# A change to a kernel

A Trainium2 kernel in raw Bass. Each change is traced through the code before it is run; then its result is given, and at the end why.

## The inputs

From the reference program:

~~~python
D_MODEL = 1024
BATCH = 1
SEQ = 512
DEPTH = 2
DEC_BATCH = 8
DEC_SEQ = 8
PAST_LEN = 256
PAGE_SIZE = 128
N_MIXERS = 2
N_A_LAYERS = (DEPTH + 1) // 2
N_B_LAYERS = DEPTH // 2
A_HEADS = 8
A_KDIM = 128
A_VDIM = 256
A_QK_WIDTH = A_HEADS * A_KDIM
A_V_WIDTH = A_HEADS * A_VDIM
A_CHUNK = 32
B_GROUPS = ((128, 1), (512, 4), (2048, 16))
B_HEADS_PER_GROUP = 4
B_HEAD_DIM = 128
B_N_HEADS = len(B_GROUPS) * B_HEADS_PER_GROUP
B_WIDTH = B_N_HEADS * B_HEAD_DIM
B_QBLOCK = 128
ROPE_THETA = 10000.0
EPS = 1e-6
kernel_name = 'hgrn2_dilated_swa_adaln_decode_step'
_drawn_inputs = setup_inputs
def setup_inputs(seed: int = 0) -> dict:
    key = jax.random.key(seed)
    ks = jax.random.split(key, 24)
    nrm = jax.random.normal
    f32 = jnp.float32
    Hg, hd = B_HEADS_PER_GROUP, B_HEAD_DIM
    return {
        'x_prompt': nrm(ks[0], (BATCH, SEQ, D_MODEL), f32),
        'x_sample': nrm(ks[1], (DEC_BATCH, DEC_SEQ, D_MODEL), f32),
        'state_hgrn': 0.5 * nrm(ks[2], (N_A_LAYERS, DEC_BATCH, A_HEADS, A_KDIM, A_VDIM), f32),
        'cache_kv_w128': nrm(ks[3], (N_B_LAYERS, DEC_BATCH, min(128, PAST_LEN), 2, Hg, hd), f32),
        'cache_kv_w512': nrm(ks[4], (N_B_LAYERS, DEC_BATCH, min(512, PAST_LEN), 2, Hg, hd), f32),
        'cache_kv_w2048': nrm(ks[5], (N_B_LAYERS, DEC_BATCH, min(2048, PAST_LEN), 2, Hg, hd), f32),
        'c_prompt': nrm(ks[6], (BATCH, D_MODEL), f32),
        'c_sample': nrm(ks[7], (DEC_BATCH, D_MODEL), f32),
        'norm_w': 1.0 + 0.01 * nrm(ks[8], (DEPTH, D_MODEL), f32),
        'ada_w': 0.5 * D_MODEL ** -0.5 * nrm(ks[9], (DEPTH, D_MODEL, 3 * D_MODEL), f32),
        'ada_b': 0.01 * nrm(ks[10], (DEPTH, 3 * D_MODEL), f32),
        'a_lower_bounds': 0.1 * nrm(ks[11], (DEPTH, A_QK_WIDTH), f32),
        'a_w_in': D_MODEL ** -0.5 * nrm(ks[12], (N_A_LAYERS, D_MODEL, 2 * A_QK_WIDTH + 2 * A_V_WIDTH), f32),
        'a_b_f': 0.1 * nrm(ks[13], (N_A_LAYERS, A_QK_WIDTH), f32),
        'a_g_norm_w': 1.0 + 0.01 * nrm(ks[14], (N_A_LAYERS, A_VDIM), f32),
        'a_w_out': A_V_WIDTH ** -0.5 * nrm(ks[15], (N_A_LAYERS, A_V_WIDTH, D_MODEL), f32),
        'b_w_in': D_MODEL ** -0.5 * nrm(ks[16], (N_B_LAYERS, D_MODEL, 4 * B_WIDTH), f32),
        'b_q_norm_w': 1.0 + 0.01 * nrm(ks[17], (N_B_LAYERS, B_HEAD_DIM), f32),
        'b_k_norm_w': 1.0 + 0.01 * nrm(ks[18], (N_B_LAYERS, B_HEAD_DIM), f32),
        'b_w_out': B_WIDTH ** -0.5 * nrm(ks[19], (N_B_LAYERS, B_WIDTH, D_MODEL), f32),
    }
def setup_inputs(seed=0):
    import zlib
    import numpy as np
    out = dict(_drawn_inputs(seed))
    spreads = {}
    factors = {'cache_kv_w128': 5.913,
     'cache_kv_w512': 8.0,
     'cache_kv_w2048': 8.0,
     'norm_w': 5.781,
     'a_g_norm_w': 8.0,
     'b_q_norm_w': 8.0,
     'b_k_norm_w': 8.0,
     'a_b_f': 3.167}
    for name, (base, spread) in spreads.items():
        noise = np.random.default_rng([zlib.crc32(name.encode()), seed]).standard_normal(out[name].shape)
        drawn = base * np.exp(spread * noise) if base else spread * noise
        out[name] = __import__('jax').numpy.asarray(drawn.astype(out[name].dtype))
    for name, factor in factors.items():
        out[name] = (out[name] * factor).astype(out[name].dtype)
    return out
~~~

## The kernel

This version passes the check below. Parts that the changes do not touch are left out, as marked.

~~~python
from contextlib import ExitStack
import numpy as np
import concourse.bass as bass
from concourse import mybir
F32 = mybir.dt.float32
F32R = mybir.dt.float32r
U8 = mybir.dt.uint8
ALU = mybir.AluOpType
ACT = mybir.ActivationFunctionType
AX_X = mybir.AxisListType.X
P = 128
D = 1024
KD = D // P
TP = 512
DB, DS = 8, 8
TS = DB * DS
T = TP + TS
HT = T // 2
# ... lines 19 to 23 left out
AH, ADK, ADV = 8, 128, 256
QKW, VW = AH * ADK, AH * ADV
CH = TP // P
LEVELS = (1, 2, 4, 8, 16, 32, 64)
MASKED = 5
BL = 32
NB = CH + 1
XS = 8
BH, BHD = 12, 128
# ... lines 33 to 92 left out
class Count:
    def __init__(self, eng, sem):
        self.eng, self.sem, self.n = eng, sem, 0
    def __call__(self, ins):
        self.n += 1
        ins.then_inc(self.sem, 1)
        self.eng.wait_ge(self.sem, self.n)
def program(nc, I, O):
    with ExitStack() as ctx:
        def sb(name, shape, dt=F32, stack=ctx):
            return stack.enter_context(nc.sbuf_tensor(name, shape, dt))
        def sem(name):
            return ctx.enter_context(nc.semaphore(name))
# ... lines 106 to 115 left out
        ident = sb("ident", [P, P])
# ... lines 117 to 130 left out
        PJ = ctx.enter_context(nc.psum_tensor("PJ", [P, 4, 512], F32))
        X = ctx.enter_context(nc.psum_tensor("X", [P, 4, 512], F32))
# ... lines 133 to 147 left out
        ada_done, amp_done = sem("ada_done"), sem("amp_done")
        adr_done, adt_done = sem("adr_done"), sem("adt_done")
        n_sq, n_ms, n_r, n_xr, n_lo = (sem(f"n_{x}") for x in "sq ms r xr lo".split())
        parked, unparked = sem("parked"), sem("unparked")
# ... lines 152 to 157 stand in the diff
        up_ready, up_read, os_ready, os_done = sem("up_ready"), sem("up_read"), sem("os_ready"), sem("os_done")
        ua_ready, ua_read, ub_read = sem("ua_ready"), sem("ua_read"), sem("ub_read")
        orow_ready, orow_done = sem("orow_ready"), sem("orow_done")
        op_ready, sq_done, ms_ready, ms_read, r_done, fin_done = (
            sem(x) for x in "op_ready sq_done ms_ready ms_read r_done fin_done".split())
# ... lines 163 to 206 left out
        FIRST_OUT0 = (("out0", 0, 0), ("out0", 0, 1), ("out0", 1, 0))
        def ada_piece(n):
            used_piece(("ada", n), adaw[n // 24], 0, KD, n % 24 * P, P)
        def ticket_w(h, t):
            return TICKETS * h + t
        def w_piece(h, n):
            if n < 2:
                split_piece(("w", h, n), aw, 0, KD, n * QKW + h * ADK, P, ticket_w(h, n))
            elif n < 4:
                split_piece(("w", h, n), aw, 4 * (n - 2), 4, 2 * QKW + h * ADV, ADV, ticket_w(h, 3))
            else:
                split_piece(("w", h, n), aw, 0, KD, 2 * QKW + VW + h * ADV + (n - 4) * P, P, ticket_w(h, n))
# ... lines 219 to 272 left out
        def split_hi(key):
            act = nc.scalar
            i = split_no[key][0]
            arrived(act, key)
            if i >= SPLITS:
                old = split_keys[i - SPLITS]
                if old[0] == "a" and old[2] in (0, 2, 4, 6):
                    act.wait_ge(half_used, 4 * old[1] + old[2] // 2 + 1)
                else:
                    act.wait_ge(pj_ready, split_no[old][1] + 1)
            n = index[key]
            size = stream[n][2] * stream[n][3]
            act.activation(w_hi[:, i % SPLITS, 0:size], raw[:, n % RAWS, 0:size], ACT.Copy).then_inc(hi_done, 1)
        def split_lo(key):
            dve = nc.vector
            i, n = split_no[key][0], index[key]
            dve.wait_ge(hi_done, i + 1)
            size = stream[n][2] * stream[n][3]
            dve.tensor_tensor(w_lo[:, i % SPLITS, 0:size], raw[:, n % RAWS, 0:size],
                              w_hi[:, i % SPLITS, 0:size].bitcast(F32), ALU.subtract).then_inc(raw_split, 1)
        def wait_read(eng, t):
            eng.wait_ge(pj_read[t % 2], t // 2 + 1)
# ... lines 295 to 302 left out
        def project_T(t, key, ks=range(KD), cut=HT):
            nc.tensor.wait_ge(raw_split, split_no[key][0] + 1)
            s = begin(t) if 0 in ks else t % 2
            wh, wl = parts_of(key)
            for k in ks:
                for i, (a, b) in enumerate(((wh, h_hi), (wh, h_lo), (wl, h_hi))):
                    for e in range(2):
                        n0, n1 = (0, cut) if e == 0 else (cut, T)
                        last = nc.tensor.matmul(PJ[:, 2 * s + e, 0:n1 - n0], a[:, k, :], b[:, k, n0:n1],
                                                start=(k == 0 and i == 0), stop=(k == KD - 1 and i == 2))
            if KD - 1 in ks:
                last.then_inc(pj_ready, 1)
# ... lines 315 to 333 left out
        def low_half(n, src, dst):
            nc.scalar.activation(dst, src[TS:P], ACT.Copy).then_inc(low_out, 1)
# ... lines 336 to 367 left out
        def turn_ada_groups(c):
            nc.tensor.wait_ge(adr_done, c + 1)
            nc.tensor.wait_ge(ada_done, c)
            for q in range(4):
                last = nc.tensor.transpose(ada_banks[c // 11][:, q * P:(q + 1) * P], adr[:, q * P:(q + 1) * P], ident[:])
            last.then_inc(adt_done, 1)
        def read_ada(layer, m0, m1, src):
            nc.vector.tensor_tensor(ada[:, layer, m0:m1, :], src,
                                    adab[:, layer, m0:m1].unsqueeze(2).to_broadcast([P, m1 - m0, NC_]),
                                    ALU.add).then_inc(ada_done, 1)
        def read_ada_chunk(chain, c):
            nc.vector.wait_ge(adt_done, c + 1)
            groups = ada_banks[c // 11].rearrange("p (m q n) -> p m n q", q=4, n=32)
            chain(nc.vector.tensor_reduce(out=adsum[:], in_=groups[:, :, 0:NC_, :], axis=AX_X, op=ALU.add))
            read_ada(c // 6, c % 6 * 4, c % 6 * 4 + 4, adsum[:])
# ... lines 383 to 400 left out
        def second_norm_act(act, chain):
# ... lines 402 to 411 left out
            act.activation(h_hi[:, :, TP:T], xa[:, :, TP:T], ACT.Copy).then_inc(n_hx, 1)
            split_hi(("a", 0, 2))
        def amplify(m):
# ... lines 415 to 418 left out
            dve.tensor_tensor(seqs(xa[:, m, TP:T]), seqs(xT1[:, m, TP:T]),
                              amp[:, m, 1:].unsqueeze(2).to_broadcast([P, DB, DS]), ALU.mult).then_inc(n_xs, 1)
        def second_norm_dve(dve):
# ... lines 422 to 442 left out
            for low_seqs in (h_lo[:, :, TP:T], h_hi[:, :, T:T + TS]):
                ins = dve.tensor_tensor(low_seqs, xa[:, :, TP:T], h_hi[:, :, TP:T].bitcast(F32), ALU.subtract)
            ins.then_inc(n_lo, 1)
# ... lines 446 to 458 left out
        def first_pe(pe):
            pe.wait_ge(s_x[0], 32)
            for k in range(KD):
# ... lines 462 to 468 left out
                pe.transpose(seqs, x_row[0:TS, CH, k * P:(k + 1) * P], ident[0:TS, 0:TS]).then_inc(x_t, 1)
                if k == 3:
                    pe.wait_ge(par_in, 16 * len(PARAMS))
                    pe.transpose(X[:, 2, 0:NPAR], par_rows, ident[0:NPAR, 0:NPAR]).then_inc(par_t, 1)
# ... lines 473 to 512 left out
        def first_act(act, chain):
# ... lines 514 to 529 left out
            for k in range(KD):
# ... lines 531 to 535 left out
                act.activation(h_hi[:, k, 0:T], oz[:, k, :], ACT.Copy).then_inc(n_hx, 1)
# ... lines 537 to 539 left out
        def first_dve(dve, chain):
# ... lines 541 to 546 left out
            def amplitudes(half):
# ... lines 548 to 551 left out
                dve.wait_ge(ada_done, 2 * half + 2)
# ... lines 553 to 618 left out
        eye = sb("eye", [P, BL], stack=st)
# ... lines 620 to 627 left out
        v_ = sb("v_", [P, 2, CH + 1, ADV], stack=st)
        s0 = sb("s0", [P, 2, DB, ADV], stack=st)
        sc = sb("sc", [P, CH, ADV], stack=st)
        kz = sb("kz", [P, 2, ADK], stack=st)
        kr = sb("kr", [P, CH, ADK], stack=st)
        at = sb("at", [P, CH, P], stack=st)
        atd = sb("atd", [P, NB, BL], stack=st)
        atz = sb("atz", [P, 2, BL], stack=st)
        qk = sb("qk", [P, len(LEVELS), T], stack=st)
        dd = sb("dd", [P, 2, T], stack=st)
        kh = sb("kh", [P, T + TS], stack=st)
        sq0 = sb("sq0", [P, 2, T], stack=st)
        os_ = sb("os_", [P, 2, TS], stack=st)
        v_low = sb("v_low", [TS, ADV], stack=st)
        qz = sb("qz", [P, 2, DB, 32], stack=st)
        orow = sb("orow", [P, ADV], stack=st)
# ... lines 644 to 648 left out
        lev_raw = oz_flat[:, 5 * D:5 * D + (MASKED + 1) * BL]
# ... lines 650 to 660 left out
        def pool_scan(pool, h):
            b = h % 2
            pool.wait_ge(dl_done, h + 1)
            wait_read(pool, ticket_w(h, 0))
# ... lines 665 to 667 left out
        def dve_level(dve, h, i):
            b, x = h % 2, XS * h + i
            dve.wait_ge(exp_done, x + 1)
            if i < 7:
# ... lines 672 to 675 left out
                dve.tensor_tensor(o[:, :, 1], blocks(q_[:, b], LEVELS[i])[:, :, 1], e[:, :, 1], ALU.mult).then_inc(lv_done, 1)
            else:
                if h >= 1:
                    dve.wait_ge(kt_ready, h)
                seqs = lambda ap: ap[:, TP:T].unsqueeze(1).to_broadcast([P, 2, TS])
                dve.tensor_tensor(kh[:, 0:TP], k_[:, b, 0:TP], dd[:, x % 2, 0:TP], ALU.mult)
                dve.tensor_tensor(kh[:, TP:].rearrange("p (y t) -> p y t", y=2), seqs(k_[:, b]), seqs(dd[:, x % 2]),
                                  ALU.mult).then_inc(lv_done, 1)
        def act_step(act, chain, h):
            b, g, f = h % 2, h - 1, h - 2
            new, scan, end = h < AH, 0 <= g < AH, 0 <= f
            def ahead(*pieces):
                for n in pieces:
                    hh, p = h + n // 6, n % 6
                    if hh < AH:
                        split_hi(("w", hh, p))
            def z_sigmoid(h, j):
                act.wait_ge(pj_ready, ticket_w(h, 4 + j) + 1)
                act.activation(halves(oz[:, 2 * h + j, :]), pj(j), ACT.Sigmoid).then_inc(z_sig, 1)
            def level_exps(i0, i1):
                for x in range(XS * h + i0, XS * h + i1):
                    n = T if x % XS in (0, 1, 2, 7) else TP
                    act.wait_ge(sub_done, x + 1)
                    act.activation(dd[:, x % 2, 0:n], dd[:, x % 2, 0:n], ACT.Exp).then_inc(exp_done, 1)
            if new:
# ... lines 701 to 703 left out
                act.wait_ge(pj_ready, ticket_w(h, 0) + 1)
                if h >= 2:
                    act.wait_ge(lv_done, XS * (h - 1))
                act.activation(halves(q_[:, b]), pj(0), ACT.Sigmoid).then_inc(q_sig, 1)
                ahead(3)
            if h == AH:
                for key in FIRST_OUT0[0:2]:
                    split_hi(key)
            if end:
                logs_and_exps()
                act.wait_ge(ms_ready, f + 1)
                act.activation(sq0[:, 0, 0:TP], X[:, 0, :], ACT.Ln, bias=eps[:, 0:1], scale=1.0 / ADV)
                act.activation(sq0[:, 0, TP:T], X[:, 1, 0:TS], ACT.Ln, bias=eps[:, 0:1], scale=1.0 / ADV).then_inc(ms_read, 1)
# ... lines 717 to 725 stand in the diff
                act.wait_ge(pj_ready, ticket_w(h, 1) + 1)
                if h >= 1:
                    act.wait_ge(b_done, h)
# ... lines 729 to 735 left out
                level_exps(0, 5 if scan else 6)
                act.wait_ge(pj_ready, ticket_w(h, 2) + 1)
                act.activation(v_[:, b, 0:CH, :].rearrange("p c v -> p (c v)"),
                               PJ[:, 0:2, :].rearrange("p e n -> p (e n)"), ACT.Copy).then_inc(pj_read[0], 1)
# ... lines 740 to 745 stand in the diff
                if g >= 1:
                    act.wait_ge(fin_done, 2 * g)
                act.activation(os_[:], X[:, 2, 384:512].rearrange("p (j t) -> p j t", j=2), ACT.Copy).then_inc(os_done, 1)
            if new:
                level_exps(5 if scan else 6, XS)
            if new:
                act.wait_ge(pj_ready, ticket_w(h, 3) + 1)
                if h:
                    wait_read(act, ticket_w(h - 1, 3))
                low_half(h, PJ[:, 2, 0:ADV], v_low[:])
                act.wait_ge(raw_used, 4 + 4 * h)
                act.activation(adr[:], PJ[:, 3, :], ACT.Copy).then_inc(adr_done, 1)
                ahead(5, 6)
                for j in range(2 if h < AH - 1 else 1):
# ... lines 760 to 766 stand in the diff
                act.wait_ge(ub_read, g + 1)
                act.dma_start(O["hgrn_sample"][0, :, g].rearrange("b k v -> k b v"), s0[:, g % 2]).then_inc(s0_out[g % 2], 16)
                act.wait_ge(op_ready, g + 1)
                chain(act.activation(sq0[:, :, 0:TP], X[:, 2:4, :], ACT.Square))
                act.activation(sq0[:, :, TP:T], os_[:], ACT.Square).then_inc(sq_done, 1)
        def gram_at(i):
            return X[:, i // 3, i % 3 * NB * BL:(i % 3 + 1) * NB * BL].rearrange("p (n t) -> p n t", t=BL)
        def dve_gram(dve, chain, g, group):
            dve.wait_ge(gram_ready, 3 * g + group + 1)
            if group == 0:
                chain(dve.tensor_tensor(atd[:], gram_at(0), eye[:].unsqueeze(1).to_broadcast([P, NB, BL]), ALU.mult))
            if group < 2:
                for i in range(max(3 * group, 1), 3 * group + 3):
                    n = NB if i <= 3 else CH
                    ins = dve.copy_predicated(atd[:, 0:n], lev[:, i - 1, :].unsqueeze(1).to_broadcast([P, n, BL]),
                                              gram_at(i)[:, 0:n])
                    if i % 3 < 2:
                        chain(ins)
# ... lines 785 to 793 stand in the diff
                for i in (6, 7):
                    for s0_, s1_, t0_, t1_ in level_blocks(i):
                        ins = dve.tensor_copy(at[s0_:s1_, :, t0_:t1_], wide_at(i)[s0_:s1_])
            ins.then_inc(gram_read, 1)
            dve.wait_ge(gram_read, 3 * g + group + 1)
        def dve_sub(dve, h, i):
            x = XS * h + i
            if x >= 2:
                dve.wait_ge(lv_done, x - 1)
            d = dd[:, x % 2]
            if i < 7:
                L = LEVELS[i]
                bb, o = blocks(b_[:], L), blocks(d, L)
                last = bb[:, :, 0, L - 1:L].to_broadcast([P, bb.shape[1], L])
                dve.tensor_tensor(o[:, :, 0], last, bb[:, :, 0], ALU.subtract)
                dve.tensor_tensor(o[:, :, 1], bb[:, :, 1], last, ALU.subtract).then_inc(sub_done, 1)
            else:
                for ap, o, n in ((b_[:, 0:TP], d[:, 0:TP], P), (b_[:, TP:T], d[:, TP:T], DS)):
                    bb, oo = (y.rearrange("p (c t) -> p c t", t=n) for y in (ap, o))
                    ins = dve.tensor_tensor(oo, bb[:, :, n - 1:n].to_broadcast([P, bb.shape[1], n]), bb, ALU.subtract)
                ins.then_inc(sub_done, 1)
        def dve_step(dve, chain, h):
            b, g, f = h % 2, h - 1, h - 2
            gb = g % 2
            new, scan, end = h < AH, 0 <= g < AH, 0 <= f
            def ahead(*pieces):
                for n in pieces:
                    hh, p = h + n // 6, n % 6
                    if hh < AH:
                        split_lo(("w", hh, p))
            def z_gate(h, j):
                dve.wait_ge(z_sig, 2 * h + j + 1)
                dve.tensor_tensor(halves(oz[:, 2 * h + j, :]), pj(j), halves(oz[:, 2 * h + j, :]),
                                  ALU.mult).then_inc(pj_read[j], 1)
            if new:
# ... lines 829 to 831 left out
            if h == AH:
                for key in FIRST_OUT0[0:2]:
                    split_lo(key)
            if h > AH:
                oz_lo(4, 13)
            if end:
                dve.wait_ge(r_done, f + 1)
                for j in range(2):
                    dve.scalar_tensor_tensor(out=sq0[:, 1, 0:TP], in0=X[:, 2 + j, :], scalar=gw[:, j:j + 1],
                                             in1=sq0[:, 0, 0:TP], op0=ALU.mult, op1=ALU.mult)
                    chain(dve.scalar_tensor_tensor(out=sq0[:, 1, TP:T], in0=os_[:, j], scalar=gw[:, j:j + 1],
                                                   in1=sq0[:, 0, TP:T], op0=ALU.mult, op1=ALU.mult))
# ... lines 844 to 852 stand in the diff
                wait_read(dve, ticket_w(h, 1))
                chain(dve.tensor_scalar(fg[:], fg[:], lb[:, 1, h:h + 1], lb[:, 0, h:h + 1], ALU.mult, ALU.add))
                if h >= 2:
                    dve.wait_ge(lv_done, XS * (h - 1))
                dve.tensor_scalar(k_[:, b], fg[:], -1.0, 1.0, ALU.mult, ALU.add).then_inc(k_done, 1)
            grams = iter(range(3 if scan else 0))
            def gram():
                for i in grams:
# ... lines 861 to 867 stand in the diff
            gram()
            if new:
                dve.wait_ge(g_done, h + 1)
                dve.tensor_tensor_scan(b_[:], reset[:], fg[:], 0.0, ALU.mult, ALU.add).then_inc(b_done, 1)
                dve.wait_ge(b_done, h + 1)
                for i in range(8):
                    if i == 4 and scan:
                        read_ada_chunk(chain, 3 + h)
                    if i in (0, 3):
                        gram()
                    if i == 6 and scan:
# ... lines 879 to 884 left out
                    if i >= 1:
                        dve_level(dve, h, i - 1)
# ... lines 887 to 896 stand in the diff
                    dve.wait_ge(sp_out, 16 * g)
                chain(dve.tensor_copy(sc[:, 0], X[:, 0, 0:ADV]))
                for c in range(1, CH):
                    ins = dve.scalar_tensor_tensor(out=sc[:, c], in0=sc[:, c - 1], scalar=dl[:, gb, c:c + 1],
                                                   in1=X[:, c // 2, c % 2 * ADV:(c % 2 + 1) * ADV],
                                                   op0=ALU.mult, op1=ALU.add)
# ... lines 903 to 908 stand in the diff
                wait_read(dve, ticket_w(h, 3))
                dve.tensor_copy(v_[TS:P, b, CH, :], v_[0:TS, b, CH, :]).then_inc(vs_done, 1)
                ahead(5, 6)
                z_gate(h, 0)
                ahead(7)
            def new_states(banks, done):
                dve.wait_ge(ua_ready, g + 1)
                for r in banks:
                    for m in range(2):
                        n = r % 2 * 4 + r // 2 * 2 + m
                        ins = dve.scalar_tensor_tensor(out=s0[:, gb, n], in0=s0[:, gb, n],
                                                       scalar=dl[:, gb, CH + n:CH + n + 1],
                                                       in1=X[:, r, m * ADV:(m + 1) * ADV],
                                                       op0=ALU.mult, op1=ALU.add)
                ins.then_inc(done, 1)
            if scan:
                new_states((2, 3), ua_read)
            if new and h < AH - 1:
                z_gate(h, 1)
# ... lines 928 to 933 stand in the diff
            gate = ada[:, layer, 2 * KD + m, 0:1]
            y, ys, x = PJ[:, 2 * s:2 * s + 2, 0:HP], PJ[:, 2 * s + 1, HP:HS], xT[:, m, 0:TP]
# ... lines 936 to 942 left out
            chain(dve.tensor_tensor(seqs(yg[:, s]), seqs(ys),
                                    ada[:, layer, 2 * KD + m, 1:].unsqueeze(2).to_broadcast([P, DB, DS]), ALU.mult))
# ... lines 945 to 948 left out
        def wide_at(i):
            L, c0 = LEVELS[i - 1], (i - 6) * CH * BL
            return X[:, 2, c0:c0 + CH * L].rearrange("p (c t) -> p c t", c=CH)
        def pe_grams(pe, g, group):
            b = g % 2
            if group == 0:
                pe.wait_ge(k_done, g + 1)
                wait_read(pe, ticket_w(g, 0))
# ... lines 957 to 963 stand in the diff
                if i < 6:
                    for n in range(NB if i <= 3 else CH):
                        for q in range(4):
                            t = n * P + BL * q if n < CH else TP + BL * (q % 2)
                            last = pe.matmul(gram_at(i)[BL * q:BL * q + BL, n], left[:, t:t + BL], right[:, t:t + BL],
                                             start=True, stop=True)
                else:
                    for c in range(CH):
                        for s0_, s1_, t0_, t1_ in level_blocks(i):
                            for r in range(s0_, s1_, BL):
                                last = pe.matmul(wide_at(i)[r:r + BL, c], left[:, c * P + r:c * P + r + BL],
# ... lines 975 to 987 stand in the diff
            for x in range(2):
                pe.matmul(X[BL * x:BL * x + BL, 2, 0:ADV], atz[:, x], v_[:, b, CH, :], start=True, stop=False)
            for i in range(2):
                for q in (2, 3, 0, 1):
                    n = q % 2 * 4 + q // 2 * 2 + i
# ... lines 993 to 1004 stand in the diff
            for j in range(2):
                last = pe.matmul(X[:, 2, 384 + j * TS:384 + (j + 1) * TS], orow[:, j * P:(j + 1) * P], twice[:],
                                 start=True, stop=True)
            last.then_inc(os_ready, 1)
        def pe_new_states(pe, g):
            for m in range(2):
                for r in range(4):
                    rows = slice(32 * r, 32 * r + 32)
                    last = pe.matmul(X[:, r, m * ADV:(m + 1) * ADV], kz[rows, m], v_[rows, g % 2, CH],
# ... lines 1014 to 1026 left out
        def pe_step(pe, h):
            b, g, f = h % 2, h - 1, h - 2
            new, scan, end = h < AH, 0 <= g < AH, 0 <= f
            if new and h:
# ... lines 1031 to 1043 stand in the diff
            def grams(n):
                if scan:
                    pe_grams(pe, g, n)
            keys = [("w", h, 2), ("w", h, 3)]
            if new:
                def between(tile):
                    if tile == 0:
                        grams(1)
                    if tile == 1:
                        if scan:
                            if g:
                                pe.wait_ge(fin_done, 2 * g)
                            turn_ada_groups(3 + h)
                        grams(2)
                        wait_read(pe, ticket_w(h, 1))
                        project_ada(16 + 4 * h, 3)
                        project_ada(17 + 4 * h, 3)
# ... lines 1061 to 1097 stand in the diff
                        last = pe.matmul(out, v_[:, g % 2, c, j * P:(j + 1) * P], at[:, c], start=True, stop=(c == 0))
                        if c:
                            last = pe.matmul(out, sc[:, c - 1, j * P:(j + 1) * P], qe[:, g % 2, c * P:(c + 1) * P],
                                             start=False, stop=True)
                last.then_inc(op_ready, 1)
# ... lines 1103 to 1123 left out
        def oz_hi(n0, n1):
            act = nc.scalar
            act.wait_ge(pj_ready, OUT0)
            for n in range(n0, n1):
                act.wait_ge(fin_done, n + 1)
                act.activation(o_hi(n), oz[:, n, :], ACT.Copy).then_inc(oh_done, 1)
        def oz_lo(n0, n1):
            for n in range(n0, n1):
                nc.vector.wait_ge(oh_done, n + 1)
                nc.vector.tensor_tensor(oz_low[:, n, :], oz[:, n, :], o_hi(n).bitcast(F32),
                                        ALU.subtract).then_inc(ol_done, 1)
# ... lines 1135 to 1139 left out
        def out0_units(upto):
            pe_out(nc.tensor, "out0", 0, range(out0_done[0], upto))
            out0_done[0] = max(out0_done[0], upto)
# ... lines 1143 to 1207 left out
        SCALE = BHD ** -0.5
# ... lines 1209 to 1255 left out
        after = {}
# ... lines 1257 to 1283 left out
        def rope_act(act, chain, j, g, c):
# ... lines 1285 to 1290 left out
            if c == 2:
                if g:
                    act.wait_ge(seq_xn, 3 * j + g)
                else:
                    wait_read(act, ticket_a(j - 1, 7) if j else ticket_w(AH - 1, 3))
# ... lines 1296 to 1299 left out
            for x in range(2 * n):
                ins = act.activation(sq_[0:p, x * BHD:(x + 1) * BHD],
# ... lines 1302 to 1307 left out
        def rope_dve(dve, chain, j, g, c):
# ... lines 1309 to 1317 left out
            dve.tensor_tensor(xn, chunk_in(j, g, c), rr[0:p, u % 2, 0:2 * n].rearrange("p (t s) -> p t s", t=n)
                              .unsqueeze(3).to_broadcast([p, n, 2, BHD]), ALU.mult).then_inc(done, 1)
# ... lines 1320 to 1403 left out
        def pe_v0_rows(pe, j):
# ... lines 1405 to 1408 left out
            pe.transpose(X[0:TS, 1, 0:P], vt0[:, TP:T], ident[:]).then_inc(v0_t, 1)
# ... lines 1410 to 1638 left out
        def act_attention(act, chain, j):
            a, old = j - 1, j > 0
            def qkt(g):
# ... lines 1642 to 1650 left out
                act.activation(qkT[:, g, :, TP:T], X[:, 2, 0:2 * TS].rearrange("p (s t) -> p s t", s=2),
                               ACT.Copy).then_inc(qkt_read, 1)
            def rows_out(a):
                act.wait_ge(vc_used, a + 1)
                act.activation(prow.rearrange("p g c -> p (g c)"), X[:, 2, 0:3 * P], ACT.Copy).then_inc(prow_done, 1)
            def pt_out(a, i):
# ... lines 1657 to 1660 left out
                act.activation(pt_flat[:, x0:x0 + (2 * TP if i else 7 * P)],
                               X[:, 0:2, :].rearrange("p e n -> p (e n)")[:, 0:(2 * TP if i else 7 * P)],
                               ACT.Copy).then_inc(pt_read, 1)
            def kt(n):
# ... lines 1665 to 1667 left out
                act.activation(kcT[:].rearrange("p (e b) k -> p e (b k)", e=2), X[:, 0:2, :], ACT.Copy).then_inc(kc_read, 1)
            def exps(g):
                act.wait_ge(s_max, 3 * j + g + 1)
                for r in range(CH):
# ... lines 1672 to 1675 left out
                    ins = act.activation(x, x, ACT.Exp, scale=SCALE, bias=low, accum_out=total)
                ins.then_inc(s_exp, 1)
# ... lines 1678 to 1685 left out
            def vt0_out():
# ... lines 1687 to 1692 left out
                act.activation(vt0[:, TP:T], PJ[:, 1, HP:HS], ACT.Copy).then_inc(pj_read[0], 1)
            def v0_out():
                act.wait_ge(v0_t, j + 1)
                act.activation(vr[:, 0, 0:CH, :], X[:, 0, :].rearrange("p (t c) -> p t c", c=P), ACT.Copy)
                act.activation(vr[0:TS, 0, CH, :], X[0:TS, 1, 0:P], ACT.Copy).then_inc(v0_done, 1)
# ... lines 1698 to 1703 left out
            def pts_out(a):
# ... lines 1705 to 1707 left out
                act.activation(pts[0:TS], X[0:TS, 2, 4 * TS:7 * TS].rearrange("p (n t) -> p n t", n=3),
                               ACT.Copy).then_inc(pts_read, 1)
            def o1_hi(n0, n1):
                for n in range(n0, n1):
# ... lines 1712 to 1714 left out
                    act.activation(o_hi(n), oz[:, n % 3 * GH + n // 3, :], ACT.Copy).then_inc(oh_done, 1)
            for k in range(12 if j < GH - 1 else 8):
# ... lines 1717 to 1720 left out
                elif 7 <= k <= 8:
                    if k == 7:
# ... lines 1723 to 1727 left out
                        for g in range(2):
                            ins = act.activation(vr[:, 1 + g, 0:CH, :], PJ[:, 0:2, :].rearrange(
                                "p e (t g c) -> p g (e t) c", g=2, c=P)[:, g], ACT.Copy)
                        ins.then_inc(pj_read[0], 1)
# ... lines 1732 to 1802 left out
        def dve_attention(dve, chain, j):
            a, old = j - 1, j > 0
            def mask(g):
# ... lines 1806 to 1809 left out
                if g == 0:
                    for t0, t1, c0 in ((0, 1, P), (1, CH, 0)):
                        ins = dve.scalar_tensor_tensor(
# ... lines 1813 to 1815 left out
                else:
                    x = p12[:, g - 1]
                    parts = ((nm[:, g], x),)
                    ins = dve.scalar_tensor_tensor(
                        out=x, in0=m12[:, g - 1, :].unsqueeze(1).to_broadcast([P, CH, P]), scalar=NEG,
                        in1=X[:, 1 + g, :].rearrange("p (r k) -> p r k", k=P), op0=ALU.mult, op1=ALU.add)
                ins.then_inc(s_mask, 1)
                dve.wait_ge(s_mask, 3 * j + g + 1)
                for low, x in parts:
                    ins = dve.tensor_reduce(out=low, in_=x, axis=AX_X, op=ALU.max, negate=True)
# ... lines 1826 to 1840 left out
            def weigh(n, nmx, w, low, n_max, maxes, done):
# ... lines 1842 to 1844 left out
                dve.tensor_tensor(w, low.unsqueeze(1).to_broadcast([n, 3, low.shape[1]]), nmx, ALU.subtract).then_inc(done, 1)
# ... lines 1846 to 1857 left out
            def z_gate(k):
                dve.wait_ge(za_sig, 3 * j + k - 8)
                z = halves(oz[:, (k - 9) * GH + j, :])
                dve.tensor_tensor(z, pj(k), z, ALU.mult).then_inc(pj_read[k % 2], 1)
                wait_read(dve, ticket_a(j, k))
            def scale_p():
# ... lines 1864 to 1866 left out
                dve.tensor_tensor(swap_z[:, 0:4 * CH].rearrange("p (t r) -> p t r", t=CH), of_t.unsqueeze(2).to_broadcast([P, CH, 4]),
                                  cx[:, 0].unsqueeze(1).to_broadcast([P, CH, 4]), ALU.mult).then_inc(swap_in, 1)
                dve.tensor_tensor(p12[:], p12[:], cx[:, 1:3].unsqueeze(3).to_broadcast([P, 2, CH, P]),
                                  ALU.mult).then_inc(p_scaled, 1)
            def stats_in():
# ... lines 1872 to 1875 left out
                dve.tensor_tensor(swap_z[:].rearrange("p (r x) -> p r x", r=4),
                                  nat.rearrange("p s t -> p (s t)").unsqueeze(1).to_broadcast(shape),
                                  of_r.unsqueeze(2).to_broadcast(shape), ALU.mult).then_inc(swap_in, 1)
            def stats_out():
# ... lines 1880 to 1882 left out
                dve.tensor_tensor(picked, X[:, 2, 384:384 + 8 * CH].rearrange("p (x t) -> p x t", t=CH),
                                  of_t.unsqueeze(1).to_broadcast(shape), ALU.mult).then_inc(swap_read, 1)
# ... lines 1885 to 1887 left out
            def scale_p0(a):
# ... lines 1889 to 1891 left out
                dve.tensor_tensor(picked, X[:, 0, 384:384 + 4 * CH].rearrange("p (t r) -> p t r", t=CH),
                                  of_r.unsqueeze(1).to_broadcast(shape), ALU.mult).then_inc(swap_read, 1)
                dve.wait_ge(swap_read, 2 * a + 2)
                chain(dve.tensor_reduce(out=cx0, in_=picked, axis=AX_X, op=ALU.add))
                for t0, t1, c0 in ((0, 1, P), (1, CH, 0)):
                    x = p0[:, t0:t1, c0:]
                    ins = dve.tensor_tensor(x, x, cx0[:, t0:t1].unsqueeze(2).to_broadcast([P, t1 - t0, 2 * P - c0]), ALU.mult)
                ins.then_inc(p_scaled, 1)
# ... lines 1900 to 1902 left out
            def seq_scale(a):
# ... lines 1904 to 1906 left out
                for g in range(3):
                    x = ps_[0:TS, SEG[g]:SEG[g + 1]]
                    ins = dve.tensor_scalar(x, x, cxs[0:TS, g:g + 1], None, ALU.mult)
                ins.then_inc(ps_scaled, 1)
# ... lines 1911 to 2012 left out
        def pe_y(pe, m):
# ... lines 2014 to 2019 left out
            pe.transpose(X[0:TS, bank + 1, 0:P], xT2[:, m, TP:T], ident[:]).then_inc(y_t, 1)
        def act_y(act, m):
# ... lines 2022 to 2026 left out
            act.activation(yr[0:TS, m % 2, CH, :], X[0:TS, bank + 1, 0:P], ACT.Copy).then_inc(y_read, 1)
# ... lines 2028 to 2036 left out
        def _(sp):
            x_tiles = I["x_prompt"][0].rearrange("(t p) f -> p t f", p=P)
            sp.dma_start(ident[:], I["c_ident"]).then_inc(s_ident, 16)
# ... lines 2040 to 2047 left out
            for n, (key, src, nk, width, freed) in enumerate(stream):
# ... lines 2049 to 2073 left out
                if key == ("out0", 1, 1):
                    sp.wait_ge(fin_done, 2 * AH)
# ... lines 2076 to 2101 left out
        def _(pool):
# ... lines 2103 to 2113 left out
            nc.gpsimd.tensor_tensor(twice[:], ident[:, 0:TS], ident[:, TS:P], ALU.add).then_inc(ones_done, 1)
# ... lines 2115 to 2171 left out
        def _(dve):
# ... lines 2173 to 2187 left out
            dve.wait_ge(ada_done, 4 + AH)
# ... lines 2189 to 2210 left out
        def _(pe):
# ... lines 2212 to 2225 left out
            pe.wait_ge(ada_done, 4 + AH)
# ... lines 2227 to 2250 left out
    arrays, I, O = {}, {}, {}
# ... lines 2252 to 2255 left out
        I[name] = nc.dram_tensor(f"in_{name}_dram", a.shape, mybir.dt.from_np(a.dtype), kind="ExternalInput").ap()
# ... lines 2257 to 2261 left out
~~~

## The check

Each version is built for the chip and then run in the instruction-level simulator with its race detector on. The run must end, and the outputs must be finite and agree with the reference within bounds. A version can fail by a data race, a semaphore race, a deadlock, NaN or inf, wrong values, a read of memory that it has not written, or a refusal by the build. The simulator fills memory that was never written with NaN and refuses most reads of bytes that still belong to an earlier tile.

## Change 1, to the kernel above

~~~diff
--- before.py
+++ after.py
@@ -152,6 +152,7 @@
         q_sig, z_sig, k_done, g_done, b_done, eb_done, dl_done, qe_done = (
             sem(x) for x in "q_sig z_sig k_done g_done b_done eb_done dl_done qe_done".split())
         sum_done, vs_done = sem("sum_done"), sem("vs_done")
+        at_done = sem("at_done")
         sub_done, exp_done, lv_done = sem("sub_done"), sem("exp_done"), sem("lv_done")
         gram_ready, gram_read = sem("gram_ready"), sem("gram_read")
         kt_ready, kr_done, kz_done = sem("kt_ready"), sem("kr_done"), sem("kz_done")
@@ -717,9 +718,9 @@
                 act.wait_ge(ms_read, f + 1)
                 act.activation(sq0[:, 0, :], sq0[:, 0, :], ACT.Exp, scale=-0.5).then_inc(r_done, 1)
             if h == AH:
+                oz_hi(0, 2)
                 z_sigmoid(AH - 1, 1)
-                split_hi(FIRST_OUT0[2])
-                oz_hi(0, 10)
+                oz_hi(2, 4)
             if h > AH:
                 oz_hi(14, 16)
             if new:
@@ -740,6 +741,13 @@
             if scan:
                 act.wait_ge(kt_ready, g + 1)
                 act.activation(kr[:].rearrange("p c k -> p (c k)"), X[:, 3, :], ACT.Copy).then_inc(kr_done, 1)
+                if h == AH:
+                    act.wait_ge(gram_read, 3 * g + 2)
+                    act.wait_ge(op_ready, g)
+                    for q in range(4):
+                        r = slice(BL * q, BL * q + BL)
+                        ins = act.activation(at[r, :, r], atd[r, 0:CH], ACT.Copy)
+                    ins.then_inc(at_done, 1)
                 act.wait_ge(orow_ready, g + 1)
                 act.activation(orow[:], X[:, 2, 0:ADV], ACT.Copy).then_inc(orow_done, 1)
                 act.wait_ge(os_ready, g + 1)
@@ -760,7 +768,8 @@
                     z_sigmoid(h, j)
                     ahead(7 + j)
             if h == AH:
-                oz_hi(10, 14)
+                oz_hi(4, 14)
+                split_hi(FIRST_OUT0[2])
             if scan:
                 act.wait_ge(up_read, g + 1)
                 act.dma_start(O["hgrn_prompt"][0, 0, g], sc[:, CH - 1, :]).then_inc(sp_out, 16)
@@ -785,9 +794,10 @@
             else:
                 if g >= 1:
                     dve.wait_ge(op_ready, g)
-                for q in range(4):
-                    r = slice(BL * q, BL * q + BL)
-                    dve.tensor_copy(at[r, :, r], atd[r, 0:CH])
+                if g < AH - 1:
+                    for q in range(4):
+                        r = slice(BL * q, BL * q + BL)
+                        dve.tensor_copy(at[r, :, r], atd[r, 0:CH])
                 for x in range(2):
                     r = slice(BL * x, BL * x + BL)
                     dve.tensor_copy(atz[r, x], atd[r, CH])
@@ -844,9 +854,9 @@
                     dve.tensor_tensor(oz[:, 2 * f + j], oz[:, 2 * f + j], sq0[:, 1], ALU.mult).then_inc(fin_done, 1)
                     dve.wait_ge(fin_done, 2 * f + j + 1)
             if h == AH:
-                z_gate(AH - 1, 1)
-                split_lo(FIRST_OUT0[2])
+                oz_lo(0, 1)
             if h > AH:
+                read_ada_chunk(chain, 2 + h)
                 oz_lo(13, 16)
             if new:
                 ahead(4)
@@ -861,7 +871,7 @@
                     dve_gram(dve, chain, g, i)
                     break
             def masked_keys():
-                dve.wait_ge(kt_ready, g + 1)
+                dve.wait_ge(kt_ready, g + 1 if g < AH - 1 else AH + 1)
                 kz_in = [P, 2, ADK]
                 dve.tensor_tensor(kz[:], X[:, 1, 0:P].unsqueeze(1).to_broadcast(kz_in),
                                   seqm[:].unsqueeze(2).to_broadcast(kz_in), ALU.mult).then_inc(kz_done, 1)
@@ -887,10 +897,8 @@
             if scan and not new:
                 gram()
                 gram()
-                oz_lo(0, 2)
-                read_ada_chunk(chain, 3 + h)
                 masked_keys()
-                oz_lo(2, 4)
+                oz_lo(1, 2)
             if scan:
                 dve.wait_ge(up_ready, g + 1)
                 if g >= 1:
@@ -903,6 +911,8 @@
                     if c < CH - 1:
                         chain(ins)
                 ins.then_inc(up_read, 1)
+            if h == AH:
+                oz_lo(2, 4)
             if new:
                 dve_level(dve, h, 7)
                 add_halves(h, PJ[:, 2, 0:ADV], v_low[:], v_[0:TS, b, CH, :])
@@ -928,6 +938,9 @@
                 ahead(8)
             if scan:
                 new_states((0, 1), ub_read)
+            if h == AH:
+                z_gate(AH - 1, 1)
+                split_lo(FIRST_OUT0[2])
         def dve_residual(dve, chain, layer, t, m, xT, yg):
             s = t % 2
             dve.wait_ge(pj_ready, t + 1)
@@ -957,7 +970,7 @@
                 if g >= 1:
                     pe.wait_ge(ms_read, g)
             if group == 2 and g >= 1:
-                pe.wait_ge(fin_done, 2 * g)
+                pe.wait_ge(fin_done, 2 * g - 1)
             for i in range(3 * group, min(3 * group + 3, 8)):
                 pe.wait_ge(lv_done, XS * g + i)
                 left, right = (k_[:, b], q_[:, b]) if i == 0 else (qk[:, i - 1], qk[:, i - 1])
@@ -975,13 +988,21 @@
                                                  right[:, c * P + t0_:c * P + t1_], start=True, stop=True)
             last.then_inc(gram_ready, 1)
         def pe_turn_keys(pe, g):
+            pe.wait_ge(lv_done, XS * g + XS)
+            if g:
+                pe.wait_ge(fin_done, 2 * g)
+            for c in range(CH):
+                last = pe.transpose(X[:, 3, c * P:(c + 1) * P], kh[:, c * P:(c + 1) * P], ident[:])
+            if g < AH - 1:
+                pe_turn_seq_keys(pe, g)
+            else:
+                last.then_inc(kt_ready, 1)
+        def pe_turn_seq_keys(pe, g):
+            pe.wait_ge(gram_read, 3 * g + 2)
+            pe.transpose(X[:, 1, 0:P], kh[:, TP:T + TS], ident[:]).then_inc(kt_ready, 1)
+        def pe_seq_rows(pe, g):
+            b = g % 2
             pe.wait_ge(gram_read, 3 * g + 3)
-            pe.wait_ge(lv_done, XS * g + XS)
-            for c in range(CH):
-                pe.transpose(X[:, 3, c * P:(c + 1) * P], kh[:, c * P:(c + 1) * P], ident[:])
-            pe.transpose(X[:, 1, 0:P], kh[:, TP:T + TS], ident[:]).then_inc(kt_ready, 1)
-        def pe_states(pe, g):
-            b = g % 2
             pe.wait_ge(vs_done, g + 1)
             pe.wait_ge(s0_in[b], 16 * (g // 2 + 1))
             pe.wait_ge(qe_done, 2 * g + 2)
@@ -993,12 +1014,15 @@
                     last = pe.matmul(X[32 * q:32 * q + 32, 2, 0:ADV], own(qz[:, b], n), s0[:, b, n],
                                      start=(i == 0 and q >= 2), stop=(i == 1))
             last.then_inc(orow_ready, 1)
+        def pe_chunk_states(pe, g):
             wait_read(pe, ticket_w(g, 2))
+            pe.wait_ge(gram_read, 3 * g + 2)
             pe.wait_ge(kr_done, g + 1)
             pe.wait_ge(kz_done, g + 1)
             for c in range(CH):
-                last = pe.matmul(X[:, c // 2, c % 2 * ADV:(c % 2 + 1) * ADV], kr[:, c], v_[:, b, c], start=True, stop=True)
+                last = pe.matmul(X[:, c // 2, c % 2 * ADV:(c % 2 + 1) * ADV], kr[:, c], v_[:, g % 2, c], start=True, stop=True)
             last.then_inc(up_ready, 1)
+        def pe_seq_out(pe, g):
             pe.wait_ge(orow_done, g + 1)
             if g == 0:
                 pe.wait_ge(ones_done, 5)
@@ -1031,13 +1055,26 @@
                 project_T(ticket_w(h, 0), ("w", h, 0))
             if end and new:
                 pe_mean(pe, f)
+            late = (ticket_w(AH - 1, 5), ("w", AH - 1, 5))
             if h == AH:
-                late = (ticket_w(AH - 1, 5), ("w", AH - 1, 5))
-                project_T(*late, range(0, 4))
+                project_T(*late, range(3, 5))
                 pe_mean(pe, f)
-                project_T(*late, range(4, KD))
+                project_T(*late, range(5, 7))
+                pe_grams(pe, g, 0)
+                project_T(*late, range(7, KD))
+                pe_grams(pe, g, 1)
+                pe_grams(pe, g, 2)
+                pe_turn_keys(pe, g)
+                out0_units(1)
+                pe_turn_seq_keys(pe, g)
+                pe_chunk_states(pe, g)
+                pe_seq_rows(pe, g)
+                out0_units(2)
+                pe_seq_out(pe, g)
             if h > AH:
-                out0_units(4)
+                out0_units(6)
+                wait_read(pe, ticket_w(AH - 1, 5))
+                turn_ada_groups(2 + h)
                 pe_mean(pe, f)
             if new and h:
                 project_T(ticket_w(h, 1), ("w", h, 1))
@@ -1061,37 +1098,33 @@
                 grams(0)
                 project_rows(ticket_w(h, 2), keys, range(CH),
                              lambda c: PJ[:, c // 2, c % 2 * ADV:(c % 2 + 1) * ADV], between)
-            elif h == AH:
-                grams(0)
-                grams(1)
-                wait_read(pe, ticket_w(AH - 1, 5))
-                turn_ada_groups(3 + h)
-                grams(2)
-            if scan:
-                if new:
-                    pe.wait_ge(ada_done, 4 + h)
+            if scan and new:
+                pe.wait_ge(ada_done, 4 + h)
                 pe_turn_keys(pe, g)
             if new:
                 project_ada(18 + 4 * h, 3)
                 project_ada(19 + 4 * h, 3)
-            if scan:
-                pe_states(pe, g)
+            if scan and new:
+                pe_seq_rows(pe, g)
+                pe_chunk_states(pe, g)
+                pe_seq_out(pe, g)
             if new:
                 project_rows(ticket_w(h, 3), keys, [CH], lambda c: PJ[:, 2, 0:ADV])
                 project_T(ticket_w(h, 4), ("w", h, 4))
             if scan:
                 pe.wait_ge(os_done, g + 1)
                 pe.wait_ge(up_read, g + 1)
-                pe.wait_ge(vs_done, g + 1)
+                pe.wait_ge(kz_done, g + 1)
                 pe_new_states(pe, g)
             if new:
                 pe.wait_ge(adr_done, 5 + h)
-                if h < AH - 1:
-                    project_T(ticket_w(h, 5), ("w", h, 5))
+                project_T(ticket_w(h, 5), ("w", h, 5), range(KD if h < AH - 1 else 3))
             elif scan:
-                out0_units(2)
+                out0_units(4)
             if scan:
                 pe.wait_ge(ua_read, g + 1)
+                if h == AH:
+                    pe.wait_ge(at_done, 1)
                 for j in range(2):
                     for c in range(CH):
                         out = X[:, 2 + j, c * P:(c + 1) * P]
~~~

### Trace

1. The hunks in order.
 - New semaphore `at_done`.
 - ACT, h=8: `oz_hi(0, 2)` now precedes `z_sigmoid(7, 1)`, then `oz_hi(2, 4)`. `oz_hi(4, 14)` and `split_hi(FIRST_OUT0[2])` come later.
 - ACT, h=8: copies the diagonal of `at` from `atd`, then increments `at_done`.
 - DVE group 2: skips those copies at g=7.
 - DVE, h=8: `oz_lo(0, 1)` early; `z_gate(7, 1)` and the third split go to the end. `read_ada_chunk(11)` moves to h=9.
 - `masked_keys` waits for `kt_ready` 9 at g=7.
 - PE group 2: waits for `fin_done` 2g-1.
 - PE: `pe_turn_keys` and `pe_states` are split into parts over X banks 0 to 3.
 - PE, h=7 and 8: the late projection runs as k 0-2, 3-4, 5-6, 7, with grams and out0 units between.
 - PE, h=9: six out0 units, then `turn_ada_groups(11)`.
 - PE: the `vs_done` wait before `pe_new_states` becomes `kz_done`.

2. Late projection. At h=7 `project_T(..., range(3))` calls `begin(t)` because 0 is in ks, and starts banks PJ 2 and 3. The later calls use `t % 2`=1 and never start again. `last.then_inc(pj_ready, 1)` fires once, at k=7. Does anything else use PJ 2 or 3 in between? Ticket (7,3) is covered by `begin`, and the ACT read of PJ[:, 3] by `pe.wait_ge(adr_done, 5 + h)`=12. The matmuls in between go to X, or to PJ 0 and 1 for even out0 tickets. The split of ("w",7,5) is issued in step 7 by `ahead(5, 6)`. The accumulation is intact.

3. Can the start of h=8 deadlock? ACT runs two FIRST_OUT0 splits, then waits for `ms_ready` 7, which PE gives through `pe_mean(6)` after k=3,4. PE's gram 0 waits for `ms_read` 7, which needs those two splits to clear. Their waits depend on SPLITS, whose value is left out. The passing order bounds it: `ahead(4)` precedes `kr_done` on ACT, for which PE waits before ticket (h,3), while piece (h,2) is released only by ticket (h,3), so SPLITS is at least 3. With 3, the first two out0 splits reuse the slots of (7,3) and (7,4), both finished in step 7. Only the third needs (7,5), and it now comes after the ACT waits on `pj_ready, OUT0`. There is no cycle here.

4. First out0 units. DVE finishes `fin_done` 13 and 14 after `r_done` 7, then `oz_lo(0, 1)` waits for `oh_done` 1. ACT's `oz_hi(0, 2)` waits for `pj_ready, OUT0`. PE reaches k=7 after gram 0, which needs only `k_done`, `lv_done` and `ms_read`. PE then writes grams 1 and 2 and the keys, and `out0_units(1)` finds its high and low parts coming. The definitions of `o_hi` and `oz_low` are left out, so their aliases cannot be judged. The printed guard on `pj_ready` still precedes every one of these writes.

5. Group 2 with 2g-1. X[2] is last read by DVE with j=0, and `fin_done` 13 comes after both reads of j=0. `wide_at` stays in bank 2: 4·32 columns, then 4·64 from 128, ending at 384. Bank 3 is read with j=1, and `pe_turn_keys` waits for `fin_done` 14 before writing it. For g<7 `between` still waits for 2g. No bank conflict.

6. Split keys. At g=7 `kt_ready` becomes 8 after bank 3 and 9 after bank 1. ACT's `kr` copy waits for 8 and reads bank 3; DVE's `masked_keys` waits for 9 and reads bank 1. Bank 1 held gram group 1, and `pe_turn_seq_keys` waits for `gram_read` 23. For g<7 a single increment still comes after all transposes, so the counts 1 to 7 are unchanged. All increments come from PE in program order, so no wait is met by a wrong one.

7. `pe_chunk_states` writes banks 0 and 1: grams read (`gram_read` 23), keys read (`kz_done` 8), `kr` ready (`kr_done` 8). `pe_seq_rows` writes bank 2 after `gram_read` 24, which also covers `atz`. DVE reaches 24 before `masked_keys`, and PE's gram 2 is already issued. `out0_units(2)` needs `oz_lo(1, 2)`, which follows `masked_keys`; ACT has already done `oz_hi(0, 2)`. `pe_seq_out` waits for `orow_done` before writing bank 2 again.

8. The ACT copy into `at`. `at[r, :, r]` and `atd[r, 0:CH]` both start at partition 32q, in SBUF, legal for an activation Copy. `atd` is final at `gram_read` 23, as DVE increments after groups 0 and 1 and then waits. The old reader of `at`, PE at g=6, is covered by `op_ready` 7. DVE's concurrent copies for i=6 and 7 go to cross-block positions, while ACT writes the four diagonal blocks; `level_blocks` itself is not printed. PE waits for `at_done` 1 and earlier for `gram_read` 24, so both writers precede the output matmuls.

9. Is ACT's order safe? `kr`, then the copies, then `orow_ready`, `os_ready` and `fin_done` 14: each comes from work PE and DVE issue without needing a later ACT step. DVE's `oz_lo(2, 4)` needs `oh_done` 4, issued before `kr`. `oz_hi(4, 14)` needs `fin_done` 14. The third split follows on both queues in the same order, and DVE's wait on `hi_done` sits after `new_states`. It holds.

10. `pe_new_states` writes banks 0 to 3: `up_read`, `kz_done` and `kr_done` cover 0, 1 and 3, and `os_done` covers 2. The dropped `vs_done` wait was already passed in `pe_seq_rows`. The output matmuls reuse banks 2 and 3 after `ua_read`.

11. Moved `z_gate(7, 1)`. It writes oz[:, 15] without a chained wait, and DVE reads that at h=9. Is the read-after-write ordered? The Trainium skill's Vector engine page says its DRAIN does not make that safe. The path: PE's `wait_read(pe, ticket_w(AH - 1, 5))` precedes `pe_mean(7)`, which gives `ms_ready` 8, then ACT's `r_done` 8, for which DVE waits before the multiply. Closed transitively.

12. Ada chunk 11. PE turns it after the same `wait_read`, so if the bank is in the odd half of PJ it is free; out0 unit 0 occupies the even half. The bank list itself is left out. At h=9 DVE does `oz_lo(4, 13)`, which feeds `out0_units(6)`; PE then transposes, then does the mean. DVE's end part waits for `r_done` 8, then `read_ada_chunk(11)` waits for `adt_done` 12. `ada_done` reaches 12 before the later `4 + AH` waits, and `adr` is not rewritten after step 7. No cycle and no missing value.

13. Forecast. No fault was found on the printed lines. The riskiest new access is ACT's write of the diagonal of `at`, closed by `act.wait_ge(op_ready, g)`, `gram_read` 23 and `pe.wait_ge(at_done, 1)`. Remaining doubt lies in the unseen aliases of `oz_low` and in `level_blocks`. The version is expected to pass.

Verdict before the run: it passes the check (chance of passing: 82 in 100).

### Result

The version passed the check.

## Why change 1 passed

A near version failed with a data race:

~~~text
PsumBankConflict: PSUM bank conflict (core 0): DVE READ(X) and the earlier PE WRITE(X) both use PSUM bank 6, partitions 0-31, and nothing orders them: the earlier instruction is PE instruction #839 and engine DVE is only synchronized with PE instructions through #818.
Prior Instruction I-6313 :  PE Matmult out=[dt.float32@X_set+1024:[[2048, 32], [1, 256]]] in=[dt.float32@s0_set:[[4096, 128], [1, 256]], dt.float32@qz_set:[[512, 128], [1, 32]]] start_tensor_calc=False stop_tensor_calc=False tile_size=(128, 32) tile_position=(0, 0) 
[cut]
~~~

From that version to this one:

~~~diff
--- before.py
+++ after.py
@@ -872,7 +872,7 @@
                     break
             def masked_keys():
-                dve.wait_ge(kt_ready, g + 1)
+                dve.wait_ge(kt_ready, g + 1 if g < AH - 1 else AH + 1)
                 kz_in = [P, 2, ADK]
-                dve.tensor_tensor(kz[:], X[:, 2, ADV:ADV + P].unsqueeze(1).to_broadcast(kz_in),
+                dve.tensor_tensor(kz[:], X[:, 1, 0:P].unsqueeze(1).to_broadcast(kz_in),
                                   seqm[:].unsqueeze(2).to_broadcast(kz_in), ALU.mult).then_inc(kz_done, 1)
             gram()
@@ -993,6 +993,12 @@
                 pe.wait_ge(fin_done, 2 * g)
             for c in range(CH):
-                pe.transpose(X[:, 3, c * P:(c + 1) * P], kh[:, c * P:(c + 1) * P], ident[:])
-            pe.transpose(X[:, 2, ADV:ADV + P], kh[:, TP:T + TS], ident[:]).then_inc(kt_ready, 1)
+                last = pe.transpose(X[:, 3, c * P:(c + 1) * P], kh[:, c * P:(c + 1) * P], ident[:])
+            if g < AH - 1:
+                pe_turn_seq_keys(pe, g)
+            else:
+                last.then_inc(kt_ready, 1)
+        def pe_turn_seq_keys(pe, g):
+            pe.wait_ge(gram_read, 3 * g + 2)
+            pe.transpose(X[:, 1, 0:P], kh[:, TP:T + TS], ident[:]).then_inc(kt_ready, 1)
         def pe_seq_rows(pe, g):
             b = g % 2
@@ -1013,4 +1019,5 @@
             pe.wait_ge(gram_read, 3 * g + 2)
             pe.wait_ge(kr_done, g + 1)
+            pe.wait_ge(kz_done, g + 1)
             for c in range(CH):
                 last = pe.matmul(X[:, c // 2, c % 2 * ADV:(c % 2 + 1) * ADV], kr[:, c], v_[:, g % 2, c], start=True, stop=True)
@@ -1060,4 +1067,5 @@
                 pe_turn_keys(pe, g)
                 out0_units(1)
+                pe_turn_seq_keys(pe, g)
                 pe_chunk_states(pe, g)
                 pe_seq_rows(pe, g)
~~~

The easiest place to break was the turned sequence keys that `masked_keys` reads on DVE. Rule, from the message and the PSUM page: an engine's read and PE's write of the same bank and quadrant must be ordered, even at disjoint columns.

In the near version the keys lay in `X[:, 2, ADV:ADV + P]`. Next `pe_seq_rows` writes `X[..., 2, 0:ADV]`. Its waits, `gram_read` 3g+3, `vs_done`, `s0_in` and `qe_done`, do not include `kz_done`. The message's output at `X_set+1024` is 2·512, bank 2 of `X`, partitions 0-31, from `s0` and `qz`: the matmul of `pe_seq_rows` with q=0, i=0. Its `s0_set` operand has offset 0, so b=0 and g is even: the ordinary path, not g=7. The part of the message shown does not name the DVE instruction; that it is `masked_keys` follows from the repair, which moves only that DVE read out of bank 2.

Here the keys go to `X[:, 1, 0:P]`, after `gram_read` 3g+2 frees bank 1, and DVE reads bank 1. `pe_seq_rows` in bank 2 then cannot meet that read. The next PE writer of bank 1, `pe_chunk_states`, has `pe.wait_ge(kz_done, g + 1)`. At g=7 the read waits for `kt_ready` 9, after the separate transpose. The kernel before the change also kept the keys in bank 1 and waited for `kz_done` before its chunk states.

On a chip. No chip run of this version is shown, and a pass in the simulator leaves that open.

The trace in hindsight. The forecast was right. The keys in bank 1 and the `kz_done` wait for g + 1 decided it; steps 6 and 7 checked bank 1 at g=7, by `kt_ready` 8 and 9 and `kz_done` 8; step 13 ranked the `at` write as riskier instead.

Step 1, "PE, h=9: six out0 units", is false: `out0_units(6)` runs from 4, so two, after 1, 1 and 2 at h=8. Step 4, gram 0 "needs only `k_done`, `lv_done` and `ms_read`", is false: `wait_read(pe, ticket_w(g, 0))` is printed there too.

Step 1, "with grams and out0 units between", is false for the out0 units: `out0_units(1)` comes after k=7, and at h=8 only `pe_mean` and gram 0 stand between the parts. Step 2 therefore does not need its out0 clause; it rests on the unprinted `begin`, and step 3 on an ACT `ahead(4)` that is not printed. The pass settles, for the simulator, the doubts about `oz_low`, `level_blocks` and the ada bank list.

To carry over. When a change moves or splits PE writes to PSUM, check for each bank that every other engine's last read is waited for before PE's next write there, even at other columns; the near version's `gram_read` wait did not cover the later read of the turned keys.
